# A change to a kernel

A Trainium2 kernel in Tile for eight cores. Each change is traced through the code before it is run; then its result is given, and at the end why.

## The inputs

From the reference program:

~~~python
D_MODEL = 2048
BATCH = 1
SEQ = 256
DEPTH = 1
HEAD_DIM = 64
MIX_WIDTH = D_MODEL
A_WIDTH = MIX_WIDTH // 2
B_WIDTH = MIX_WIDTH - A_WIDTH
A_HEADS = A_WIDTH // HEAD_DIM
B_Q_HEADS = B_WIDTH // HEAD_DIM
B_KV_HEADS = max(1, B_Q_HEADS // 8)
B_GROUP = B_Q_HEADS // B_KV_HEADS
KV_B_WIDTH = B_KV_HEADS * HEAD_DIM
QKV_WIDTH = 3 * A_WIDTH + B_WIDTH + 2 * KV_B_WIDTH
DILATED_PATTERNS = ((128, 1), (512, 4), (2048, 16))
SWA_WINDOW = 128
BLOCK = 128
D_FF = ((8 * D_MODEL // 3 + 255) // 256) * 256
PLE_DIM = 256
ALIBI_MAX_BIAS = 8.0
EPS = 1e-6
kernel_name = 'hybrid_dilated_swa_macaron_layer'
_drawn_inputs = setup_float32
def setup_float32(seed: int = 0) -> dict:
    key = jax.random.key(0)
    keys = jax.random.split(key, 32)
    ctr = [0]
    def nk():
        ctr[0] += 1
        return keys[ctr[0] - 1]
    def w(shape, fan_in):
        return jax.random.normal(nk(), (DEPTH,) + shape, jnp.float32) * (fan_in ** -0.5)
    def gain(n):
        return 1.0 + 0.05 * jax.random.normal(nk(), (DEPTH, n), jnp.float32)
    def small(shape, scale):
        return scale * jax.random.normal(nk(), (DEPTH,) + shape, jnp.float32)
    return {
        'x': jax.random.normal(nk(), (BATCH, SEQ, D_MODEL), jnp.float32),
        'p': jax.random.normal(nk(), (DEPTH, BATCH, SEQ, PLE_DIM), jnp.float32),
        'g_ffn1_pre': gain(D_MODEL),
        'w_ffn1_gate': w((D_MODEL, D_FF), D_MODEL),
        'w_ffn1_up': w((D_MODEL, D_FF), D_MODEL),
        'w_ffn1_down': w((D_FF, D_MODEL), D_FF),
        'g_ffn1_post': gain(D_MODEL),
        'g_mix_pre': gain(D_MODEL),
        'w_qkv': w((D_MODEL, QKV_WIDTH), D_MODEL),
        'b_qkv': small((QKV_WIDTH,), 0.02),
        'attn_sinks': small((B_KV_HEADS, B_GROUP), 1.0),
        'g_out_a': gain(A_WIDTH),
        'g_out_b': gain(B_WIDTH),
        'w_o': w((MIX_WIDTH, D_MODEL), MIX_WIDTH),
        'b_o': small((D_MODEL,), 0.02),
        'g_mix_post': gain(D_MODEL),
        'g_ffn2_pre': gain(D_MODEL),
        'w_ffn2_gate': w((D_MODEL, D_FF), D_MODEL),
        'w_ffn2_up': w((D_MODEL, D_FF), D_MODEL),
        'w_ffn2_down': w((D_FF, D_MODEL), D_FF),
        'g_ffn2_post': gain(D_MODEL),
        'g_ple_pre': gain(D_MODEL),
        'w_ple_gate': w((D_MODEL, D_MODEL), D_MODEL),
        'w_ple_proj': w((PLE_DIM, D_MODEL), PLE_DIM),
        'g_ple_post': gain(D_MODEL),
    }
def setup_float32(seed=0):
    import zlib
    import numpy as np
    out = dict(_drawn_inputs(seed))
    spreads = {}
    factors = {'g_out_b': 2.67,
     'b_o': 4.583,
     'g_ffn2_pre': 2.939,
     'g_ffn2_post': 4.181,
     'g_ple_pre': 17.917,
     'g_out_a': 3.781,
     'g_ple_post': 3.139}
    for name, (base, spread) in spreads.items():
        noise = np.random.default_rng([zlib.crc32(name.encode()), seed]).standard_normal(out[name].shape)
        drawn = base * np.exp(spread * noise) if base else spread * noise
        out[name] = jnp.asarray(drawn.astype(out[name].dtype))
    for name, factor in factors.items():
        out[name] = (out[name] * factor).astype(out[name].dtype)
    return out
def setup_inputs():
    return {k: jnp.asarray(v).astype(jnp.bfloat16) for k, v in setup_float32(0).items()}
~~~

## The kernel

This version passes the check below.

~~~python
import numpy as np
import concourse.bass as bass
from concourse import mybir
BF = mybir.dt.bfloat16
F32 = mybir.dt.float32
F32R = mybir.dt.float32r
I32 = mybir.dt.int32
ALU = mybir.AluOpType
ACT = mybir.ActivationFunctionType
AX = mybir.AxisListType
ALL = ("core_a", "core_b", "hbm")
GROUP = [list(range(8))]
D = 2048
EPS = 1e-6
MAGIC = float(0x5F3759DF)
def input_shard_spec():
    col3 = (None, None, ALL)
    own = (None, ALL)
    return {
        "w_ffn1_gate": col3, "w_ffn1_up": col3, "w_ffn1_down": col3,
        "w_ffn2_gate": col3, "w_ffn2_up": col3, "w_ffn2_down": col3,
        "w_o": col3, "w_ple_gate": col3, "w_ple_proj": col3,
        "g_ffn1_post": own, "g_mix_pre": own, "g_mix_post": own, "b_o": own,
        "g_ffn2_pre": own, "g_ffn2_post": own, "g_ple_pre": own, "g_ple_post": own,
        "g_out_a": own, "g_out_b": own,
        "attn_sinks": (None, "core_a", ("core_b", "hbm")),
    }
def tables():
    q = np.arange(128)[:, None]
    k = np.arange(128)[None, :]
    dist = np.stack([128 + q - k, q - k], axis=1)
    count = ((dist >= 0) & (dist <= 128)).astype(np.float64)
    count += (dist >= 0) & (dist % 4 == 0)
    count += (dist >= 0) & (dist % 16 == 0)
    log_a = np.where(count > 0, np.log(np.maximum(count, 1)), -1e30)
    mask_b = np.where((dist >= 0) & (dist <= 127), 0.0, -1e30)
    sub = -np.stack([log_a, mask_b], axis=1)
    c = np.arange(8)
    slopes = np.stack([2.0 ** -(c + 0.25), 2.0 ** -(c + 0.75), 2.0 ** -(c + 0.5), 2.0 ** -(c + 1.0)], axis=1)
    both = np.concatenate([dist.reshape(128, 256), sub.reshape(128, 512)], axis=1)
    return both.astype(np.float32), slopes.astype(np.float32), np.eye(128, dtype=np.float32)
class Stream:
    def __init__(self, gen, prio):
        self.gen, self.prio, self.ready, self.light = gen, prio, 0.0, False
def weave(streams):
    now = 0.0
    live = list(streams)
    cur = live[0]
    while live:
        able = [s for s in live if s.ready <= now]
        if not able:
            now = min(s.ready for s in live)
            continue
        light = [s for s in able if s.light]
        if light:
            run = min(light, key=lambda s: s.prio)
        else:
            if cur not in able:
                cur = min(able, key=lambda s: s.prio)
            run = cur
        try:
            busy, lat, at, run.light = step(next(run.gen))
        except StopIteration:
            live.remove(run)
            continue
        now += busy
        run.ready = max(now + lat, at)
def step(t):
    busy, lat, at, light = tuple(t) + (0.0, False)[len(t) - 2:]
    return busy, lat, at, light
MM = 0.0665
def kernel(tc, ins, outs):
    E = mybir.EngineType
    with tc.manual_schedule(engines={E.PE, E.DVE, E.Activation, E.Pool, E.SP}):
        build(tc, ins, outs)
def build(tc, ins, outs):
    nc = tc.nc
    V, S, PE, SP, GP = nc.vector, nc.scalar, nc.tensor, nc.sync, nc.gpsimd
    both_np, slopes_np, eye_np = tables()
    t_both = nc.inline_tensor(both_np, name="t_both")
    t_slopes = nc.inline_tensor(slopes_np, name="t_slopes")
    t_eye = nc.inline_tensor(eye_np, name="t_eye")
    with tc.sbuf_pool(name="main", bufs=1) as mp, tc.sbuf_pool(name="work", bufs=2) as wp, \
            tc.sbuf_pool(name="big", bufs=1) as bp, tc.psum_pool(name="ps", bufs=8) as pp:
        def psum(dtype=F32):
            return pp.tile([128, 512 if dtype != BF else 1024], dtype, tag="ps", name="ps")
        recent = []
        def load(out, in_, depth):
            ins_ = SP.dma_start(out=out, in_=in_)
            if len(recent) >= depth:
                tc.add_manual_dep(ins_.ins, recent[-depth].ins.name,
                                  mybir.DependencyInfo(mybir.DependencyClass.Sync, mybir.DependencyReason.DATA), reason="few loads in flight")
            recent.append(ins_)
        NEAR, FAR = 4, 3
        x_sb = mp.tile([128, 2, D], BF, tag="x_sb", name="x_sb")
        for hf in range(2):
            load(x_sb[:, hf, :], ins["x"][0, hf * 128:(hf + 1) * 128, :], 8)
        eye = mp.tile([128, 128], F32, name="eye")
        S.dma_start(out=eye[:], in_=t_eye[:, :])
        rows = mp.tile([16, 128], BF, name="rows")
        S.dma_start(out=rows[:], in_=ins["g_ffn1_pre"][0:1, :].rearrange("o (c p) -> (o c) p", p=128))
        pid_gp = GP.partition_id()
        GAINS = ("g_ffn1_post", "g_mix_pre", "g_mix_post", "b_o", "g_ffn2_pre", "g_ffn2_post", "g_ple_pre", "g_ple_post")
        wide = mp.tile([1, 8, 256], BF, name="wide")
        for i, name in enumerate(GAINS):
            S.dma_start(out=wide[0:1, i, :], in_=ins[name][0:1, :])
        NROW = 7
        rows2 = mp.tile([NROW, 128], BF, name="rows2")
        col_of = {}
        at = 0
        for name in ("g_out_a", "g_out_b"):
            S.dma_start(out=rows2[at:at + 1, :], in_=ins[name][0:1, :])
            col_of[name] = at
            at += 1
        sink_bf = mp.tile([128, 2], BF, name="sink_bf")
        S.dma_start(out=sink_bf[:], in_=ins["attn_sinks"][0, 0:1, :].to_broadcast([128, 2]))
        bq = ins["b_qkv"]
        for name, off in (("b_qa", 0), ("b_ka", 1024), ("b_va", 2048), ("b_qb", 3072)):
            GP.dma_start(out=rows2[at:at + 1, :], in_=bq[0:1, bass.ds(pid_gp * 128 + off, 128)])
            col_of[name] = at
            at += 1
        GP.dma_start(out=rows2[at:at + 1, 0:64], in_=bq[0:1, bass.ds((pid_gp // 4) * 64 + 4096, 64)])
        GP.dma_start(out=rows2[at:at + 1, 64:128], in_=bq[0:1, bass.ds((pid_gp // 4) * 64 + 4224, 64)])
        col_of["b_kvb"] = at
        slope = mp.tile([128, 4], F32, name="slope")
        GP.dma_start(out=slope[:], in_=t_slopes[bass.ds(pid_gp, 1), :].to_broadcast([128, 4]))
        GUCOLS = ((0, 256), (256, 448))
        def load_gu(n, depth):
            tiles = []
            vg = ins[f"w_ffn{n}_gate"][0].rearrange("(c p) f -> p c f", p=128)
            vu = ins[f"w_ffn{n}_up"][0].rearrange("(c p) f -> p c f", p=128)
            for g, (c0, w) in enumerate(GUCOLS):
                parts = []
                for k in range(4):
                    t = mp.tile([128, 4, 2, w], BF, tag=f"gu{g}_{k}", name=f"gu{n}_{g}_{k}")
                    load(t[:, :, 0, :], vg[:, 4 * k:4 * k + 4, c0:c0 + w], depth)
                    load(t[:, :, 1, :], vu[:, 4 * k:4 * k + 4, c0:c0 + w], depth)
                    parts.append(t)
                tiles.append(parts)
            return tiles
        def load_down(n, depth):
            v = ins[f"w_ffn{n}_down"][0].rearrange("(s r) c -> s r c", r=704)
            full = []
            for t0, nt in ((0, 2), (2, 2), (4, 1)):
                t = mp.tile([128, 8, nt, 256], BF, tag=f"wd{t0}", name=f"wd{n}_{t0}")
                for j in range(nt):
                    for sh in range(2):
                        load(t[:, 4 * sh:4 * sh + 4, j, :],
                             v[4 * sh:4 * sh + 4, (t0 + j) * 128:(t0 + j + 1) * 128, :].rearrange("s p c -> p s c"), depth)
                full.append(t)
            half = mp.tile([128, 4, 256], BF, tag="wdh", name=f"wdh{n}")
            vh = v[:, 640:704, :].rearrange("(s e) p c -> e p s c", e=2)
            load(half[0:64, :, :], vh[0], depth)
            load(half[64:128, :, :], vh[1], depth)
            return full, half
        u1_t = mp.tile([128, 4096], BF, tag="u1", name="u1")
        gu1 = load_gu(1, NEAR)
        pid_sp = SP.partition_id()
        x_own = bp.tile([128, 2, 256], BF, tag="pr1", name="x_own")
        load(x_own[:], ins["x"][0, :, bass.ds(pid_sp * 256, 256)].rearrange("(h t) c -> t h c", h=2), NEAR)
        both = bp.tile([128, 6, 128], F32, tag="sc1", name="both")
        load(both[:], t_both[:, :].rearrange("p (a k) -> p a k", k=128), NEAR)
        wd1 = load_down(1, NEAR)
        wqkv = mp.tile([128, 16, 640], BF, tag="wqkv", name="wqkv")
        vq = ins["w_qkv"][0].rearrange("(c p) f -> p c f", p=128)
        QA, KA, QB, KVB, VA = range(5)
        for i, off in ((QA, 0), (KA, 1024), (QB, 3072), (KVB, None), (VA, 2048)):
            for hk in range(2):
                ck = slice(8 * hk, 8 * hk + 8)
                if off is None:
                    load(wqkv[:, ck, i * 128:i * 128 + 64], vq[:, ck, bass.ds((pid_sp // 4) * 64 + 4096, 64)], NEAR)
                    load(wqkv[:, ck, i * 128 + 64:i * 128 + 128], vq[:, ck, bass.ds((pid_sp // 4) * 64 + 4224, 64)], NEAR)
                else:
                    load(wqkv[:, ck, i * 128:(i + 1) * 128], vq[:, ck, bass.ds(pid_sp * 128 + off, 128)], NEAR)
        wo = u1_t[:].rearrange("p (c f) -> p c f", c=16)
        p_sb = mp.tile([128, 2, 256], BF, name="p_sb")
        wpp = mp.tile([128, 2, 256], BF, name="wpp")
        later = {}
        def load_later():
            vo = ins["w_o"][0].rearrange("(c p) f -> p c f", p=128)
            for k in range(4):
                load(wo[:, 4 * k:4 * k + 4, :], vo[:, 4 * k:4 * k + 4, :], FAR)
            load(p_sb[:], ins["p"][0, 0].rearrange("(h t) c -> t h c", h=2), FAR)
            load(wpp[:], ins["w_ple_proj"][0].rearrange("(c p) f -> p c f", p=128), FAR)
            later["gu2"] = load_gu(2, FAR)
            later["wd2"] = load_down(2, FAR)
            later["wpg"] = wpg = mp.tile([128, 16, 256], BF, tag="wqkv", name="wpg")
            vp = ins["w_ple_gate"][0].rearrange("(c p) f -> p c f", p=128)
            for k in range(4):
                load(wpg[:, 4 * k:4 * k + 4, :], vp[:, 4 * k:4 * k + 4, :], FAR)
        ones_b = mp.tile([128, 512], BF, name="ones_b")
        V.memset(ones_b[:], 1.0)
        ones_r = mp.tile([128, 128], F32R, name="ones_r")
        V.memset(ones_r[:].bitcast(F32), 1.0)
        mhalf = mp.tile([128, 2], F32, name="mhalf")
        V.memset(mhalf[:], -0.5)
        eye_b = mp.tile([128, 128], BF, name="eye_b")
        V.tensor_copy(eye_b[:], eye[:])
        warm = mp.tile([128, 1], F32, name="warm")
        S.activation(warm[:], eye[:, 0:1], ACT.Exp)
        def keep_warm(n):
            pw = psum()
            for _ in range(n):
                PE.matmul(pw[:], lhsT=ones_b[:, 0:128], rhs=ones_b[:], start=True, stop=True)
        def rsqrt(ms, out):
            n = out.shape[1]
            GP.tensor_tensor(out, ms, mhalf[:, 0:n], ALU.pow)
        def bcast_rows(r, dst):
            diag = wp.tile([128, 128], F32R, name="diag")
            V.tensor_scalar(diag[:], eye[:], r, None, ALU.mult)
            yield 0.0, 0.5, 0.0, True
            pb = psum()
            PE.matmul(pb[:, 0:128], lhsT=ones_r[:], rhs=diag[:], start=True, stop=True)
            S.copy(dst, pb[:, 0:128])
        keep_warm(7)
        pre1 = mp.tile([128, 16], F32, name="pre1")
        pt = psum(BF)
        PE.transpose(pt[:, 0:16], rows[0:16, :], eye_b[0:16, 0:16])
        V.tensor_copy(pre1[:], pt[:, 0:16])
        u1 = u1_t[:].rearrange("p (h c t) -> p h c t", h=2, c=16)
        rh = [mp.tile([128, 1], F32, name=f"rh{hf}") for hf in range(2)]
        Rh = [mp.tile([128, 128], F32, name=f"Rh{hf}") for hf in range(2)]
        h2 = mp.tile([128, 2], F32, name="h2")
        bias = mp.tile([128, 4, 2, 128], F32, name="bias")
        junk = bias[:].rearrange("p h b k -> p (h b k)").bitcast(BF)
        for hf in range(2):
            for b in range(2):
                pt = psum(BF)
                ptv = pt[:].rearrange("p (c t) -> p c t", c=8)
                for j in range(8):
                    c = 8 * b + j
                    PE.transpose(ptv[:, j, :], x_sb[:, hf, c * 128:(c + 1) * 128], eye_b[:])
                V.tensor_tensor(u1[:, hf, 8 * b:8 * b + 8, :], ptv, pre1[:, 8 * b:8 * b + 8].unsqueeze(2).to_broadcast([128, 8, 128]), ALU.mult)
            S.activation(junk, x_sb[:, hf, :], ACT.Square, accum_out=h2[:, hf:hf + 1])
        def x_stats(hf):
            ms = wp.tile([128, 1], F32, name="ms")
            V.tensor_scalar(ms[:], h2[:, hf:hf + 1], 1.0 / D, EPS, ALU.mult, ALU.add)
            rsqrt(ms[:], rh[hf][:])
            yield from bcast_rows(rh[hf][:], Rh[hf][:])
        cols = mp.tile([128, NROW], F32, name="cols")
        gb = mp.tile([128, 8, 256], BF, name="gb")
        h_own = [mp.tile([128, 256], F32, name=f"h{hf}") for hf in range(2)]
        a_own = [mp.tile([128, 256], F32, name=f"a{hf}") for hf in range(2)]
        gpp = [mp.tile([128, 256], F32, name=f"gpp{k}") for k in range(3)]
        sink = mp.tile([128, 2], F32, name="sink")
        nsink = mp.tile([128, 2], F32, name="nsink")
        pT = mp.tile([128, 2, 256], BF, name="pT")
        e_sb = mp.tile([128, 2, 256], F32, name="e_sb")
        def col(name):
            c = col_of[name]
            return cols[:, c:c + 1]
        def gain(name):
            return gb[:, GAINS.index(name), :]
        def late_gains():
            pt = psum(BF)
            PE.transpose(pt[:, 0:NROW], rows2[:], eye_b[0:NROW, 0:NROW])
            V.tensor_copy(cols[:], pt[:, 0:NROW])
            for k in range(4):
                pg = psum()
                PE.matmul(pg[:], lhsT=ones_b[0:1, 0:128], rhs=wide[0:1, 2 * k:2 * k + 2, :].rearrange("o a c -> o (a c)"), start=True, stop=True)
                S.copy(gb[:, 2 * k:2 * k + 2, :], pg[:].rearrange("p (a c) -> p a c", a=2))
            for name, f in (("g_ffn1_post", 0.25), ("g_ffn2_post", 0.25), ("g_ple_post", 0.5)):
                V.tensor_scalar(gain(name), gain(name), f, None, ALU.mult)
            for k, (a, b) in enumerate((("g_ffn1_post", "g_mix_pre"), ("g_mix_post", "g_ffn2_pre"), ("g_ffn2_post", "g_ple_pre"))):
                V.tensor_tensor(gpp[k][:], gain(a), gain(b), ALU.mult)
        def late_h():
            for hf in range(2):
                V.tensor_copy(h_own[hf][:], x_own[:, hf, :])
                V.tensor_tensor(a_own[hf][:], x_own[:, hf, :], gain("g_mix_pre"), ALU.mult)
        def late_bias():
            for h in range(4):
                a = 2 + 2 * (h // 2)
                V.scalar_tensor_tensor(bias[:, h], both[:, 0:2, :], slope[:, h:h + 1], both[:, a:a + 2, :], ALU.mult, ALU.add)
            V.tensor_copy(sink[:], sink_bf[:])
            V.tensor_scalar(nsink[:], sink[:], -1.0, None, ALU.mult)
        def late_e():
            pt = psum(BF)
            ptv = pt[:, 0:512].rearrange("p (m t) -> p m t", m=2)
            for m in range(2):
                for hf in range(2):
                    PE.transpose(ptv[:, m, hf * 128:(hf + 1) * 128], p_sb[:, hf, m * 128:(m + 1) * 128], eye_b[:])
            S.copy(pT[:], ptv)
            for hf in range(2):
                pe = psum()
                for c in range(2):
                    PE.matmul(pe[:, 0:256], lhsT=pT[:, c, hf * 128:(hf + 1) * 128], rhs=wpp[:, c, :], start=(c == 0), stop=(c == 1))
                S.copy(e_sb[:, hf, :], pe[:, 0:256])
        hb = [[
            mp.tile([128, 8, 2, 128], BF, name=f"hb0_{hf}"),
            mp.tile([128, 8, 2, 128], BF, name=f"hb1_{hf}"),
            mp.tile([128, 8, 128], BF, name=f"hb2_{hf}"),
            mp.tile([128, 8, 128], BF, name=f"hb3_{hf}"),
        ] for hf in range(2)]
        ub = [mp.tile([128, 8, 2, 128], BF, name=f"ub{hf}") for hf in range(2)]
        ob = [hb[hf][0] for hf in range(2)]
        fb_all = mp.tile([128, 2, 8, 256], BF, tag="x_sb", name="fb_all")
        fb = [fb_all[:, hf] for hf in range(2)]
        sb1 = [[mp.tile([128, 8], F32, name=f"sb1_{k}_{hf}") for hf in range(2)] for k in range(3)]
        sb2 = [[mp.tile([128, 8, 2], F32, name=f"sb2_{k}_{hf}") for hf in range(2)] for k in range(3)]
        sbo = [mp.tile([128, 8, 2], F32, name=f"sbo{hf}") for hf in range(2)]
        sbp = [mp.tile([128, 8], F32, name=f"sbp{hf}") for hf in range(2)]
        shared = hb[0] + hb[1] + ub + [fb_all] + sum(sb1, []) + sum(sb2, []) + sbo + sbp
        state = {}
        def send(dst, src, pattern):
            cc = state["cc"]
            sem = state["sems"].pop(0)
            inc = cc.remote_dma_broadcast_einops(dst, src, remote_sem=sem, repeat=pattern)
            cc.wait_inc(sem, inc, acquire=[dst])
        mixes = {}
        GU_AT = ((8.2, 9.8, 11.4, 13.0), (15.7, 18.5, 21.2, 24.0))
        def mix_tail(n, gu):
            if n not in mixes:
                mixes[n] = []
                for k in range(4):
                    t = mp.tile([128, 4, 2, 64], BF, tag=f"mix{k}", name=f"mix{n}_{k}")
                    V.tensor_copy(t[:], gu[1][k][:, :, :, 384:448])
                    mixes[n].append(t)
            return mixes[n]
        def gate_up(n, gu, ucol, hf):
            R = Rh[hf]
            for g in range(3):
                if g < 2:
                    mix = None
                    regs = [(lambda c, gate=gate, i=i, g=g: gu[g][c // 4][:, c % 4, gate, i * 128:(i + 1) * 128]) for gate in range(2) for i in range(2)]
                else:
                    mix = mix_tail(n, gu)
                    regs = [(lambda c, gate=gate: gu[1][c // 4][:, c % 4, gate, 256:384]) for gate in range(2)]
                    regs.append(lambda c: mix[c // 4][:, c % 4, :, :].rearrange("p a k -> p (a k)"))
                bank = psum()
                for c in range(16):
                    if n == 1 and g < 2 and c % 4 == 0:
                        yield 0.0, 0.0, GU_AT[g][c // 4]
                    for k, w in enumerate(regs):
                        PE.matmul(bank[:, k * 128:(k + 1) * 128], lhsT=w(c), rhs=ucol(c), start=(c == 0 and k == 0), stop=(c == 15), skip_group_check=True)
                    if c % 2 and c < 15:
                        yield 2 * len(regs) * MM, 0.0
                if g == 1:
                    mix_tail(n, gu)
                if n == 1 and g == 0:
                    yield 2 * len(regs) * MM, 0.0
                    yield from x_stats(hf)
                else:
                    yield 2 * len(regs) * MM, 0.0
                if g < 2:
                    Rb = R[:].unsqueeze(1).to_broadcast([128, 2, 128])
                    bv = bank[:].rearrange("p (g i t) -> p g i t", g=2, i=2)
                    tt = wp.tile([128, 2, 128], F32, name="tt")
                    th = wp.tile([128, 2, 128], F32, name="th")
                    V.tensor_tensor(tt[:], bv[:, 0], Rb, ALU.mult)
                    S.activation(th[:], tt[:], ACT.Tanh, scale=0.5)
                    w_ = wp.tile([128, 2, 128], F32, name="w_")
                    V.tensor_tensor(w_[:], bv[:, 1], Rb, ALU.mult)
                    V.scalar_tensor_tensor(tt[:], th[:], 1.0, tt[:], ALU.add, ALU.mult)
                    src = wp.tile([128, 2, 128], BF, name="hsrc")
                    V.tensor_tensor(src[:], tt[:], w_[:], ALU.mult)
                    send(hb[hf][g][:], src[:], "R p i t -> S p R i t")
                else:
                    bv = bank[:, 0:384].rearrange("p (k t) -> p k t", k=3)
                    tt = bp.tile([128, 3, 128], F32, tag=f"tt3{hf}", name="tt3")
                    V.tensor_tensor(tt[:], bv, R[:].unsqueeze(1).to_broadcast([128, 3, 128]), ALU.mult)
                    th = wp.tile([128, 2, 128], F32, name="th")
                    S.activation(th[:, 0, :], tt[:, 0, :], ACT.Tanh, scale=0.5)
                    S.activation(th[0:64, 1, :], tt[0:64, 2, :], ACT.Tanh, scale=0.5)
                    up = wp.tile([64, 128], F32, name="uph")
                    S.copy(up[:], tt[64:128, 2, :])
                    s3 = wp.tile([128, 2, 128], F32, name="w_")
                    src = wp.tile([128, 2, 128], BF, name="hsrc")
                    V.scalar_tensor_tensor(s3[:, 0, :], th[:, 0, :], 1.0, tt[:, 0, :], ALU.add, ALU.mult)
                    V.tensor_tensor(src[:, 0, :], s3[:, 0, :], tt[:, 1, :], ALU.mult)
                    send(hb[hf][2][:], src[:, 0, :], "R p t -> S p R t")
                    V.scalar_tensor_tensor(s3[0:64, 1, :], th[0:64, 1, :], 1.0, tt[0:64, 2, :], ALU.add, ALU.mult)
                    V.tensor_tensor(src[0:64, 1, :], s3[0:64, 1, :], up[:], ALU.mult)
                    send(hb[hf][3][0:64, :, :], src[0:64, 1, :], "R p t -> S p R t")
                if n == 1 and g == 2 and hf == 0:
                    late_h()
                    late_bias()
                if n == 1 and g == 0 and hf == 1:
                    late_gains()
        def down(wd, hf, out):
            full, half = wd
            pf = psum()
            order = []
            for g in range(2):
                for s in range(8):
                    for i in range(2):
                        order.append((full[g][:, s, i, :], hb[hf][g][:, s, i, :]))
            for s in range(8):
                order.append((full[2][:, s, 0, :], hb[hf][2][:, s, :]))
            for s in range(4):
                order.append((half[:, s, :], hb[hf][3][:, 2 * s, :]))
            for k, (w, h) in enumerate(order):
                if k == 32:
                    pair = hb[hf][3][:].rearrange("p (s e) t -> p s e t", e=2)
                    V.tensor_copy(pair[64:128, :, 0, :], pair[0:64, :, 1, :])
                PE.matmul(pf[:, 0:256], lhsT=h, rhs=w, start=(k == 0), stop=(k == len(order) - 1))
                if k % 4 == 3:
                    yield 8 * MM, 0.0
            out.append(pf[:, 0:256])
        def transition(k, f, fscale, post, pre, nxt, hf):
            h, a = h_own[hf], a_own[hf]
            st = wp.tile([128, 1], F32, name="st")
            st2 = wp.tile([128, 2], F32, name="st2")
            jk = wp.tile([128, 256], BF, name="jk")
            fg = wp.tile([128, 256], F32, name="fg")
            b = wp.tile([128, 256], F32, name="b")
            S.activation(jk[:], f, ACT.Square, scale=fscale, accum_out=st[:])
            send(sb1[k][hf][:].unsqueeze(2), st[:], "R p f -> S p R f")
            V.tensor_tensor(fg[:], f, gain(post), ALU.mult)
            V.tensor_tensor(b[:], f, gpp[k][:], ALU.mult)
            S.activation(jk[:], fg[:], ACT.Square, accum_out=st2[:, 1:2])
            jk2 = wp.tile([128, 256], BF, name="jk2")
            V.tensor_tensor_reduce(jk2[:], h[:], fg[:], 2.0, 0.0, ALU.mult, ALU.add, st2[:, 0:1])
            send(sb2[k][hf][:], st2[:], "R p f -> S p R f")
            yield 0.0, 1.6, 0.0, True
            ms = wp.tile([128, 1], F32, name="ms")
            V.tensor_scalar(ms8(), sb1[k][hf][:], 1.0 / D, EPS / 8, ALU.mult, ALU.add, accum_out=ms[:])
            rf = wp.tile([128, 1], F32, name="rf")
            rsqrt(ms[:], rf[:])
            u = wp.tile([128, 256], BF, name="u")
            V.scalar_tensor_tensor(u[:], b[:], rf[:], a[:], ALU.mult, ALU.add)
            yield 0.0, 1.6, 0.0, True
            pt = psum(BF)
            for m in range(2):
                PE.transpose(pt[:, m * 128:(m + 1) * 128], u[:, m * 128:(m + 1) * 128], eye_b[:])
            uT = wp.tile([128, 2, 128], BF, name="uT")
            S.copy(uT[:], pt[:, 0:256].rearrange("p (m t) -> p m t", m=2))
            send(ub[hf][:], uT[:], "R p m t -> S p R m t")
            sm = wp.tile([128, 2], F32, name="sm")
            V.tensor_reduce(sm[:], sb2[k][hf][:].rearrange("p r f -> p f r"), AX.X, ALU.add)
            t1 = wp.tile([128, 1], F32, name="t1")
            V.scalar_tensor_tensor(t1[:], sm[:, 1:2], rf[:], sm[:, 0:1], ALU.mult, ALU.add)
            V.scalar_tensor_tensor(h[:], fg[:], rf[:], h[:], ALU.mult, ALU.add)
            V.scalar_tensor_tensor(h2[:, hf:hf + 1], t1[:], rf[:], h2[:, hf:hf + 1], ALU.mult, ALU.add)
            ms2 = wp.tile([128, 1], F32, name="ms")
            V.tensor_scalar(ms2[:], h2[:, hf:hf + 1], 1.0 / D, EPS, ALU.mult, ALU.add)
            rsqrt(ms2[:], rh[hf][:])
            if nxt is not None:
                V.tensor_tensor(a[:], h[:], gain(nxt), ALU.mult)
                yield 0.13, 1.6, 0.0, True
                yield from bcast_rows(rh[hf][:], Rh[hf][:])
                yield 0.07, 0.4
            else:
                yield 0.13, 2.5
        kaT = mp.tile([128, 256], BF, name="kaT")
        kbT = mp.tile([128, 256], BF, name="kbT")
        va = mp.tile([128, 2, 128], BF, name="va")
        vb = mp.tile([128, 2, 64], BF, name="vb")
        AT = {QA: 41.0, KA: 44.0, QB: 47.0, KVB: 50.0, VA: 53.5}
        def attention(hf, out):
            tok = slice(hf * 128, (hf + 1) * 128)
            uv = ub[hf][:].rearrange("p r m t -> p (r m) t")
            Rb = Rh[hf][:].unsqueeze(1).to_broadcast([128, 2, 128])
            nb = hf + 1
            nk = 128 * nb
            bl = bias[:, :, 2 - nb:2, :].rearrange("p h b k -> p h (b k)")
            qT = wp.tile([128, 2, 128], BF, name="qT")
            sc = bp.tile([128, 4, nk], F32, tag=f"sc{hf}", name="sc")
            pr = bp.tile([128, 4, nk], BF, tag=f"pr{hf}", name="pr")
            prT = bp.tile([128, 4, nb, 128], BF, tag=f"prT{hf}", name="prT")
            mneg = wp.tile([128, 4], F32, name="mneg")
            es = wp.tile([128, 2], F32, name="es")
            den = wp.tile([128, 4], F32, name="den")
            rden = wp.tile([128, 4], F32, name="rden")
            def proj(dst, i):
                yield 0.0, 0.0, AT[i]
                for c in range(16):
                    PE.matmul(dst, lhsT=wqkv[:, c, i * 128:(i + 1) * 128], rhs=uv[:, c, :], start=(c == 0), stop=(c == 15))
                    if c % 4 == 3:
                        yield 4 * MM, 0.0
            def scores(ab, kT):
                for j in range(2):
                    r = slice(64 * j, 64 * j + 64)
                    h = 2 * ab + j
                    ps = psum()
                    PE.matmul(ps[:, 0:nk], lhsT=qT[r, ab, :], rhs=kT[r, 0:nk], start=True, stop=True)
                    first = 1e30 if ab == 0 else nsink[:, j:j + 1]
                    V.tensor_tensor_reduce(sc[:, h, :], ps[:, 0:nk], bl[:, h, :], 1.0, first, ALU.add, ALU.min, mneg[:, h:h + 1])
                    S.activation(pr[:, h, :], sc[:, h, :], ACT.Exp, bias=mneg[:, h:h + 1], scale=-1.0, accum_out=den[:, h:h + 1])
                    if ab:
                        S.activation(es[:, j:j + 1], sink[:, j:j + 1], ACT.Exp, bias=mneg[:, h:h + 1])
                yield 0.2, 0.0
            def divide(ab):
                hh = slice(2 * ab, 2 * ab + 2)
                if ab:
                    V.tensor_tensor(den[:, hh], den[:, hh], es[:], ALU.add)
                V.reciprocal(rden[:, hh], den[:, hh])
                for h in (2 * ab, 2 * ab + 1):
                    V.tensor_scalar(pr[:, h, :], pr[:, h, :], rden[:, h:h + 1], None, ALU.mult)
            def turn(ab):
                hh = slice(2 * ab, 2 * ab + 2)
                pt = psum(BF)
                ptv = pt[:, 0:2 * nk].rearrange("p (h b q) -> p h b q", h=2, b=nb)
                for j in range(2):
                    for b in range(nb):
                        PE.transpose(ptv[:, j, b, :], pr[:, 2 * ab + j, b * 128:(b + 1) * 128], eye_b[:])
                S.copy(prT[:, hh], ptv)
            def values(ab, po):
                for j in range(2):
                    for b in range(nb):
                        vv = va[:, b, 64 * j:64 * j + 64] if ab == 0 else vb[:, b, :]
                        PE.matmul(po[64 * j:64 * j + 64, 0:128], lhsT=vv, rhs=prT[:, 2 * ab + j, b, :], start=(b == 0), stop=(b == nb - 1))
            while hf == 1 and "keys" not in later:
                yield 0.0, 0.1
            pa = psum()
            yield from proj(pa[:, 0:128], QA)
            yield from proj(pa[:, 128:256], KA)
            ta = wp.tile([128, 2, 128], F32, name="tt")
            V.tensor_tensor(ta[:], pa[:, 0:256].rearrange("p (a t) -> p a t", a=2), Rb, ALU.mult)
            V.tensor_scalar(qT[:, 0, :], ta[:, 0, :], col("b_qa"), -0.125, ALU.add, ALU.mult)
            S.activation(kaT[:, tok], ta[:, 1, :], ACT.Identity, bias=col("b_ka"))
            pb = psum()
            yield from proj(pb[:, 0:128], QB)
            yield from scores(0, kaT)
            yield from proj(pb[:, 128:256], KVB)
            tb = wp.tile([128, 2, 128], F32, name="th")
            V.tensor_tensor(tb[:], pb[:, 0:256].rearrange("p (a t) -> p a t", a=2), Rb, ALU.mult)
            kc = col("b_kvb")
            S.activation(kbT[0:64, tok], tb[0:64, 1, :], ACT.Identity, bias=kc[0:64])
            S.activation(kbT[64:128, tok], tb[0:64, 1, :], ACT.Identity, bias=kc[0:64])
            V.tensor_scalar(qT[:, 1, :], tb[:, 0, :], col("b_qb"), -0.125, ALU.add, ALU.mult)
            vbT = wp.tile([128, 128], BF, name="vbT")
            V.tensor_scalar(vbT[64:128, :], tb[64:128, 1, :], kc[64:128], None, ALU.add)
            divide(0)
            yield 0.0, 0.0, AT[VA] if hf == 0 else 0.0
            pv = psum()
            for c in range(16):
                if c == 8:
                    yield from scores(1, kbT)
                PE.matmul(pv[:, 0:128], lhsT=uv[:, c, :], rhs=wqkv[:, c, VA * 128:VA * 128 + 128], start=(c == 0), stop=(c == 15))
            S.activation(va[:, hf, :], pv[:, 0:128], ACT.Copy, scale=rh[hf][:])
            pt = psum(BF)
            PE.transpose(pt[:, 0:64], vbT[64:128, :], eye_b[64:128, 64:128])
            turn(0)
            V.tensor_copy(vb[:, hf, :], pt[:, 0:64])
            later["keys"] = True
            divide(1)
            yield 1.3, 0.8, 0.0, True
            po = [psum(), psum()]
            values(0, po[0])
            turn(1)
            yield 0.4, 0.5, 0.0, True
            values(1, po[1])
            og = wp.tile([128, 2, 128], BF, name="og")
            V.tensor_scalar(og[:, 0, :], po[0][:, 0:128], col("b_va"), col("g_out_a"), ALU.add, ALU.mult)
            V.tensor_scalar(og[:, 1, :], po[1][:, 0:128], col("g_out_b"), None, ALU.mult)
            send(ob[hf][:], og[:], "R p m t -> S p R m t")
            q = wp.tile([128, 2, 128], BF, name="oq")
            S.activation(q[:, 0, :], po[0][:, 0:128], ACT.Square, bias=col("b_va"))
            S.activation(q[:, 1, :], po[1][:, 0:128], ACT.Square)
            yield 0.3, 1.1, 0.0, True
            ps = psum()
            for j in range(2):
                PE.matmul(ps[:, j:j + 1], lhsT=q[:, j, :], rhs=ones_b[:, 0:1], start=True, stop=True)
            st = wp.tile([128, 2], F32, name="ost")
            V.tensor_copy(st[:], ps[:, 0:2])
            send(sbo[hf][:], st[:], "R p f -> S p R f")
            yield 0.1, 1.6
            ms = wp.tile([128, 2], F32, name="oms")
            for j in range(2):
                V.tensor_scalar(ms8(), sbo[hf][:, :, j], 1.0 / 1024, EPS / 8, ALU.mult, ALU.add, accum_out=ms[:, j:j + 1])
            ro = wp.tile([128, 2], F32, name="ro")
            rsqrt(ms[:], ro[:])
            pw = psum()
            for a in range(2):
                for s in range(8):
                    PE.matmul(pw[:, a * 256:(a + 1) * 256], lhsT=ob[hf][:, s, a, :], rhs=wo[:, a * 8 + s, :], start=(s == 0), stop=(s == 7))
                yield 16 * MM, 0.0
            f = wp.tile([128, 256], F32, name="f")
            V.scalar_tensor_tensor(f[:], pw[:, 256:512], ro[:, 1:2], gain("b_o"), ALU.mult, ALU.add)
            V.scalar_tensor_tensor(f[:], pw[:, 0:256], ro[:, 0:1], f[:], ALU.mult, ALU.add)
            out.append(f[:])
            yield 0.0, 0.9
        def ms8():
            jk = wp.tile([128, 8], F32, name="ms8")
            return jk[:]
        def ple(hf):
            tok = slice(hf * 128, (hf + 1) * 128)
            uv = ub[hf][:].rearrange("p r m t -> p (r m) t")
            rhh = wp.tile([128, 1], F32, name="rhh")
            V.tensor_scalar(rhh[:], rh[hf][:], 0.5, None, ALU.mult)
            pg = psum()
            for c in range(16):
                PE.matmul(pg[:, 0:256], lhsT=uv[:, c, :], rhs=later["wpg"][:, c, :], start=(c == 0), stop=(c == 15))
                if c % 4 == 3:
                    yield 8 * MM, 0.0
            th = wp.tile([128, 256], F32, name="th")
            S.activation(th[:], pg[:, 0:256], ACT.Tanh, scale=rhh[:])
            pr = wp.tile([128, 256], F32, name="tt")
            V.scalar_tensor_tensor(pr[:], th[:], 1.0, e_sb[:, hf, :], ALU.add, ALU.mult)
            st = wp.tile([128, 1], F32, name="st")
            jk = wp.tile([128, 256], BF, name="jk")
            S.activation(jk[:], pr[:], ACT.Square, scale=0.5, accum_out=st[:])
            send(sbp[hf][:].unsqueeze(2), st[:], "R p f -> S p R f")
            V.tensor_tensor(pr[:], pr[:], gain("g_ple_post"), ALU.mult)
            yield 0.0, 2.4, 0.0, True
            ms = wp.tile([128, 1], F32, name="ms")
            V.tensor_scalar(ms8(), sbp[hf][:], 1.0 / D, EPS / 8, ALU.mult, ALU.add, accum_out=ms[:])
            r = wp.tile([128, 1], F32, name="rf")
            rsqrt(ms[:], r[:])
            o = wp.tile([128, 256], BF, name="u")
            V.scalar_tensor_tensor(o[:], pr[:], r[:], h_own[hf][:], ALU.mult, ALU.add)
            send(fb[hf], o[:], "R p f -> S p R f")
            SP.dma_start(out=outs[0][0, tok, :], in_=fb[hf].rearrange("p r f -> p (r f)"))
            yield 0.0, 3.0
        def half(hf):
            yield from gate_up(1, gu1, lambda c: u1[:, hf, c, :], hf)
            if hf == 1:
                load_later()
            yield 0.0, 3.0
            pf = []
            yield from down(wd1, hf, pf)
            yield from transition(0, pf[0], 0.5, "g_ffn1_post", "g_mix_pre", "g_ffn2_pre", hf)
            f = []
            yield from attention(hf, f)
            if hf == 0:
                late_e()
            yield from transition(1, f[0], 1.0, "g_mix_post", "g_ffn2_pre", "g_ple_pre", hf)
            uv = ub[hf][:].rearrange("p r m t -> p (r m) t")
            yield from gate_up(2, later["gu2"], lambda c: uv[:, c, :], hf)
            yield 0.0, 3.0
            pf = []
            yield from down(later["wd2"], hf, pf)
            yield from transition(2, pf[0], 0.5, "g_ffn2_post", "g_ple_pre", None, hf)
            yield from ple(hf)
        with tc.collective(replica_groups=GROUP, shared_outs=[t[:] for t in shared], sems=48) as cc:
            state["cc"], state["sems"] = cc, list(cc.sems)
            weave([Stream(half(0), 0), Stream(half(1), 1)])
~~~

## The check

Each version is built for the chip and then run in the instruction-level simulator with its race detector on. The run must end, and the outputs must be finite and agree with the reference within bounds. A version can fail by a data race, a semaphore race, a deadlock, NaN or inf, wrong values, a read of memory that it has not written, or a refusal by the build. The simulator fills memory that was never written with NaN and refuses most reads of bytes that still belong to an earlier tile. Tile gives a tile its slot at its first write; tiles of one tag take their slots in the order in which the code first writes them, while other ready work may be reordered; a deadlock over slots is found when the kernel is built. The race detector takes semaphore waits and drains, with what follows from them, as order. Queue order serves between TensorE's matmuls and transposes, except in the row-tile case below; on another engine it does not order a compute instruction's write after an earlier compute instruction's read, whatever the distance. It also counts as data races, when nothing orders them, two engines on one PSUM bank and 32-partition quadrant, reads included; two matmuls from different row tiles of one tiling mode into one bank and quadrant; and two Pool instructions in which different Q7 cores both read or both write the same 16 partitions, the cores being counted from each operand's start partition. A wait on an engine's compute instruction covers its earlier compute instructions. Most reads of SBUF or PSUM bytes last written under another tensor's name are refused, padding included.

## Change 1, to the kernel above

~~~diff
--- before.py
+++ after.py
@@ -25,20 +25,9 @@
         "g_out_a": own, "g_out_b": own,
         "attn_sinks": (None, "core_a", ("core_b", "hbm")),
     }
-def tables():
-    q = np.arange(128)[:, None]
-    k = np.arange(128)[None, :]
-    dist = np.stack([128 + q - k, q - k], axis=1)
-    count = ((dist >= 0) & (dist <= 128)).astype(np.float64)
-    count += (dist >= 0) & (dist % 4 == 0)
-    count += (dist >= 0) & (dist % 16 == 0)
-    log_a = np.where(count > 0, np.log(np.maximum(count, 1)), -1e30)
-    mask_b = np.where((dist >= 0) & (dist <= 127), 0.0, -1e30)
-    sub = -np.stack([log_a, mask_b], axis=1)
+def slopes_table():
     c = np.arange(8)
-    slopes = np.stack([2.0 ** -(c + 0.25), 2.0 ** -(c + 0.75), 2.0 ** -(c + 0.5), 2.0 ** -(c + 1.0)], axis=1)
-    both = np.concatenate([dist.reshape(128, 256), sub.reshape(128, 512)], axis=1)
-    return both.astype(np.float32), slopes.astype(np.float32), np.eye(128, dtype=np.float32)
+    return np.stack([2.0 ** -(c + 0.25), 2.0 ** -(c + 0.75), 2.0 ** -(c + 0.5), 2.0 ** -(c + 1.0)], axis=1).astype(np.float32)
 class Stream:
     def __init__(self, gen, prio):
         self.gen, self.prio, self.ready, self.light = gen, prio, 0.0, False
@@ -76,10 +65,7 @@
 def build(tc, ins, outs):
     nc = tc.nc
     V, S, PE, SP, GP = nc.vector, nc.scalar, nc.tensor, nc.sync, nc.gpsimd
-    both_np, slopes_np, eye_np = tables()
-    t_both = nc.inline_tensor(both_np, name="t_both")
-    t_slopes = nc.inline_tensor(slopes_np, name="t_slopes")
-    t_eye = nc.inline_tensor(eye_np, name="t_eye")
+    t_slopes = nc.inline_tensor(slopes_table(), name="t_slopes")
     with tc.sbuf_pool(name="main", bufs=1) as mp, tc.sbuf_pool(name="work", bufs=2) as wp, \
             tc.sbuf_pool(name="big", bufs=1) as bp, tc.psum_pool(name="ps", bufs=8) as pp:
         def psum(dtype=F32):
@@ -95,10 +81,10 @@
         x_sb = mp.tile([128, 2, D], BF, tag="x_sb", name="x_sb")
         for hf in range(2):
             load(x_sb[:, hf, :], ins["x"][0, hf * 128:(hf + 1) * 128, :], 8)
-        eye = mp.tile([128, 128], F32, name="eye")
-        S.dma_start(out=eye[:], in_=t_eye[:, :])
         rows = mp.tile([16, 128], BF, name="rows")
         S.dma_start(out=rows[:], in_=ins["g_ffn1_pre"][0:1, :].rearrange("o (c p) -> (o c) p", p=128))
+        dist = wp.tile([128, 2, 128], I32, name="tt")
+        GP.iota(dist[:], pattern=[[-128, 2], [-1, 128]], base=128, channel_multiplier=1)
         pid_gp = GP.partition_id()
         GAINS = ("g_ffn1_post", "g_mix_pre", "g_mix_post", "b_o", "g_ffn2_pre", "g_ffn2_post", "g_ple_pre", "g_ple_post")
         wide = mp.tile([1, 8, 256], BF, name="wide")
@@ -133,8 +119,10 @@
                 parts = []
                 for k in range(4):
                     t = mp.tile([128, 4, 2, w], BF, tag=f"gu{g}_{k}", name=f"gu{n}_{g}_{k}")
-                    load(t[:, :, 0, :], vg[:, 4 * k:4 * k + 4, c0:c0 + w], depth)
-                    load(t[:, :, 1, :], vu[:, 4 * k:4 * k + 4, c0:c0 + w], depth)
+                    step_c = 4 if w == 256 else 2
+                    for c in range(0, 4, step_c):
+                        for i, src in enumerate((vg, vu)):
+                            load(t[:, c:c + step_c, i, :], src[:, 4 * k + c:4 * k + c + step_c, c0:c0 + w], depth)
                     parts.append(t)
                 tiles.append(parts)
             return tiles
@@ -156,22 +144,19 @@
         u1_t = mp.tile([128, 4096], BF, tag="u1", name="u1")
         gu1 = load_gu(1, NEAR)
         pid_sp = SP.partition_id()
-        x_own = bp.tile([128, 2, 256], BF, tag="pr1", name="x_own")
-        load(x_own[:], ins["x"][0, :, bass.ds(pid_sp * 256, 256)].rearrange("(h t) c -> t h c", h=2), NEAR)
-        both = bp.tile([128, 6, 128], F32, tag="sc1", name="both")
-        load(both[:], t_both[:, :].rearrange("p (a k) -> p a k", k=128), NEAR)
         wd1 = load_down(1, NEAR)
         wqkv = mp.tile([128, 16, 640], BF, tag="wqkv", name="wqkv")
         vq = ins["w_qkv"][0].rearrange("(c p) f -> p c f", p=128)
         QA, KA, QB, KVB, VA = range(5)
         for i, off in ((QA, 0), (KA, 1024), (QB, 3072), (KVB, None), (VA, 2048)):
-            for hk in range(2):
-                ck = slice(8 * hk, 8 * hk + 8)
-                if off is None:
+            for hk in range(4):
+                ck = slice(4 * hk, 4 * hk + 4)
+                if off is not None:
+                    load(wqkv[:, ck, i * 128:(i + 1) * 128], vq[:, ck, bass.ds(pid_sp * 128 + off, 128)], NEAR)
+                elif hk % 2:
+                    ck = slice(4 * hk - 4, 4 * hk + 4)
                     load(wqkv[:, ck, i * 128:i * 128 + 64], vq[:, ck, bass.ds((pid_sp // 4) * 64 + 4096, 64)], NEAR)
                     load(wqkv[:, ck, i * 128 + 64:i * 128 + 128], vq[:, ck, bass.ds((pid_sp // 4) * 64 + 4224, 64)], NEAR)
-                else:
-                    load(wqkv[:, ck, i * 128:(i + 1) * 128], vq[:, ck, bass.ds(pid_sp * 128 + off, 128)], NEAR)
         wo = u1_t[:].rearrange("p (c f) -> p c f", c=16)
         p_sb = mp.tile([128, 2, 256], BF, name="p_sb")
         wpp = mp.tile([128, 2, 256], BF, name="wpp")
@@ -194,10 +179,32 @@
         V.memset(ones_r[:].bitcast(F32), 1.0)
         mhalf = mp.tile([128, 2], F32, name="mhalf")
         V.memset(mhalf[:], -0.5)
+        both = bp.tile([128, 6, 128], F32, tag="sc1", name="both")
+        df, sub_a, sub_b = both[:, 0:2, :], both[:, 2:4, :], both[:, 4:6, :]
+        eye = mp.tile([128, 128], F32, name="eye")
         eye_b = mp.tile([128, 128], BF, name="eye_b")
-        V.tensor_copy(eye_b[:], eye[:])
+        V.tensor_copy(df, dist[:])
+        V.tensor_scalar(eye_b[:], df[:, 1, :], 0.0, None, ALU.is_equal)
+        V.tensor_scalar(eye[:], df[:, 1, :], 0.0, None, ALU.is_equal)
+        low = wp.tile([128, 2, 128], I32, name="th")
+        cnt = wp.tile([128, 2, 128], F32, name="w_")
+        V.tensor_single_scalar(low[:], dist[:], 3, ALU.bitwise_and)
+        V.tensor_scalar(cnt[:], low[:], 0, None, ALU.is_equal)
+        V.tensor_single_scalar(low[:], dist[:], 15, ALU.bitwise_and)
+        V.scalar_tensor_tensor(cnt[:], low[:], 0.0, cnt[:], ALU.is_equal, ALU.add)
+        V.scalar_tensor_tensor(cnt[:], df, 128.0, cnt[:], ALU.is_le, ALU.add)
+        V.scalar_tensor_tensor(cnt[:], df, 0.0, cnt[:], ALU.is_ge, ALU.mult)
+        V.tensor_scalar(sub_a, cnt[:], 0.0, 1e30, ALU.is_equal, ALU.mult)
+        part = wp.tile([128, 2, 128], F32, name="th")
+        for c in (2, 3):
+            V.tensor_scalar(part[:], cnt[:], float(c), -float(np.log(c)), ALU.is_equal, ALU.mult)
+            V.tensor_tensor(sub_a, sub_a, part[:], ALU.add)
+        V.tensor_scalar(sub_b, df, 0.0, 1e30, ALU.is_lt, ALU.mult)
+        V.tensor_scalar(part[:], df, 127.0, 1e30, ALU.is_gt, ALU.mult)
+        V.tensor_tensor(sub_b, sub_b, part[:], ALU.add)
         warm = mp.tile([128, 1], F32, name="warm")
-        S.activation(warm[:], eye[:, 0:1], ACT.Exp)
+        S.activation(warm[:], mhalf[:, 0:1], ACT.Exp)
+        pid_act = S.partition_id()
         def keep_warm(n):
             pw = psum()
             for _ in range(n):
@@ -222,7 +229,8 @@
         Rh = [mp.tile([128, 128], F32, name=f"Rh{hf}") for hf in range(2)]
         h2 = mp.tile([128, 2], F32, name="h2")
         bias = mp.tile([128, 4, 2, 128], F32, name="bias")
-        junk = bias[:].rearrange("p h b k -> p (h b k)").bitcast(BF)
+        gb = mp.tile([128, 8, 256], BF, name="gb")
+        junk = gb[:].rearrange("p a c -> p (a c)")
         for hf in range(2):
             for b in range(2):
                 pt = psum(BF)
@@ -238,7 +246,6 @@
             rsqrt(ms[:], rh[hf][:])
             yield from bcast_rows(rh[hf][:], Rh[hf][:])
         cols = mp.tile([128, NROW], F32, name="cols")
-        gb = mp.tile([128, 8, 256], BF, name="gb")
         h_own = [mp.tile([128, 256], F32, name=f"h{hf}") for hf in range(2)]
         a_own = [mp.tile([128, 256], F32, name=f"a{hf}") for hf in range(2)]
         gpp = [mp.tile([128, 256], F32, name=f"gpp{k}") for k in range(3)]
@@ -265,8 +272,8 @@
                 V.tensor_tensor(gpp[k][:], gain(a), gain(b), ALU.mult)
         def late_h():
             for hf in range(2):
-                V.tensor_copy(h_own[hf][:], x_own[:, hf, :])
-                V.tensor_tensor(a_own[hf][:], x_own[:, hf, :], gain("g_mix_pre"), ALU.mult)
+                S.copy(h_own[hf][:], x_sb[:, hf, bass.ds(pid_act * 256, 256)])
+                V.tensor_tensor(a_own[hf][:], h_own[hf][:], gain("g_mix_pre"), ALU.mult)
         def late_bias():
             for h in range(4):
                 a = 2 + 2 * (h // 2)
@@ -398,6 +405,7 @@
             out.append(pf[:, 0:256])
         def transition(k, f, fscale, post, pre, nxt, hf):
             h, a = h_own[hf], a_own[hf]
+            last = k == 2 and hf == 1
             st = wp.tile([128, 1], F32, name="st")
             st2 = wp.tile([128, 2], F32, name="st2")
             jk = wp.tile([128, 256], BF, name="jk")
@@ -411,7 +419,9 @@
             jk2 = wp.tile([128, 256], BF, name="jk2")
             V.tensor_tensor_reduce(jk2[:], h[:], fg[:], 2.0, 0.0, ALU.mult, ALU.add, st2[:, 0:1])
             send(sb2[k][hf][:], st2[:], "R p f -> S p R f")
-            yield 0.0, 1.6, 0.0, True
+            if last:
+                keep_warm(4)
+            yield 0.0, 2.4, 0.0, True
             ms = wp.tile([128, 1], F32, name="ms")
             V.tensor_scalar(ms8(), sb1[k][hf][:], 1.0 / D, EPS / 8, ALU.mult, ALU.add, accum_out=ms[:])
             rf = wp.tile([128, 1], F32, name="rf")
@@ -440,6 +450,8 @@
                 yield from bcast_rows(rh[hf][:], Rh[hf][:])
                 yield 0.07, 0.4
             else:
+                if last:
+                    keep_warm(6)
                 yield 0.13, 2.5
         kaT = mp.tile([128, 256], BF, name="kaT")
         kbT = mp.tile([128, 256], BF, name="kbT")
@@ -547,29 +559,31 @@
             q = wp.tile([128, 2, 128], BF, name="oq")
             S.activation(q[:, 0, :], po[0][:, 0:128], ACT.Square, bias=col("b_va"))
             S.activation(q[:, 1, :], po[1][:, 0:128], ACT.Square)
-            yield 0.3, 1.1, 0.0, True
+            yield 0.3, 0.8, 0.0, True
             ps = psum()
             for j in range(2):
                 PE.matmul(ps[:, j:j + 1], lhsT=q[:, j, :], rhs=ones_b[:, 0:1], start=True, stop=True)
             st = wp.tile([128, 2], F32, name="ost")
             V.tensor_copy(st[:], ps[:, 0:2])
             send(sbo[hf][:], st[:], "R p f -> S p R f")
-            yield 0.1, 1.6
+            yield 0.1, 2.2, 0.0, True
             ms = wp.tile([128, 2], F32, name="oms")
             for j in range(2):
                 V.tensor_scalar(ms8(), sbo[hf][:, :, j], 1.0 / 1024, EPS / 8, ALU.mult, ALU.add, accum_out=ms[:, j:j + 1])
             ro = wp.tile([128, 2], F32, name="ro")
             rsqrt(ms[:], ro[:])
+            yield 0.0, 0.4
             pw = psum()
             for a in range(2):
                 for s in range(8):
                     PE.matmul(pw[:, a * 256:(a + 1) * 256], lhsT=ob[hf][:, s, a, :], rhs=wo[:, a * 8 + s, :], start=(s == 0), stop=(s == 7))
-                yield 16 * MM, 0.0
+                    if s % 4 == 3:
+                        yield 8 * MM, 0.0
             f = wp.tile([128, 256], F32, name="f")
             V.scalar_tensor_tensor(f[:], pw[:, 256:512], ro[:, 1:2], gain("b_o"), ALU.mult, ALU.add)
             V.scalar_tensor_tensor(f[:], pw[:, 0:256], ro[:, 0:1], f[:], ALU.mult, ALU.add)
             out.append(f[:])
-            yield 0.0, 0.9
+            yield 0.0, 0.3, 0.0, True
         def ms8():
             jk = wp.tile([128, 8], F32, name="ms8")
             return jk[:]
~~~

### Trace

1. The hunks, in order.
 - `tables()` becomes `slopes_table()`; the DRAM tables `t_both` and `t_eye` go.
 - `dist`, I32 [128,2,128], work tag "tt", is written by `GP.iota`.
 - `load_gu` splits the 448-wide loads by two chunks.
 - `x_own` (tag "pr1") and the load of `both` go; the `wqkv` loads are split by four.
 - `both`, `eye` and `eye_b` are computed on the Vector engine, with `low`/`part` (tag "th") and `cnt` (tag "w_"). `warm` reads `mhalf`; `pid_act` is new.
 - `junk` moves from `bias` to `gb`.
 - `late_h` reads `x_sb` on the Scalar engine.
 - `transition` gains `keep_warm(4)` and `keep_warm(6)`; yields change there and in `attention`.

2. The iota gives 128 + p - 128b - k. Block 0 is 128+q-k and block 1 is q-k, as in the old table. `V.tensor_copy(df, dist[:])` converts integers of at most 255 in size, which fp32 holds exactly. Block 1 is zero exactly on the diagonal, so both identities are right.

3. Is the count right? `dist & 3` and `dist & 15` are zero exactly for multiples of 4 and 16, negatives included. Adding `df <= 128` and multiplying by `df >= 0` gives the old count. At dist = 0 it is 3; at 130 it is 0; at 132 it is 1; at 144 it is 2; at -16 it is 0. `sub_a` is then 1e30, 0, -log 2 or -log 3, which equals `-log_a`. `sub_b` is 1e30 below 0 or above 127, never both. The Trainium skill says bitwise operations pass raw bits and take an immediate as a raw 32-bit pattern; the integer literals 3 and 15 fit that. The encoding by the builder is not printed, and nothing shown speaks against it. The values hold.

4. Do the scratch tags collide? In "th", `low` takes one slot and `part` the other. `part` is written three times under one tile. `dist` holds one "tt" slot until the second `bitwise_and`, which precedes every gate tile in Vector program order. `both` is 6*128*4 = 3072 bytes in "sc1", under the 4096 bytes of `sc` for hf=1. All six blocks are written before `late_bias`, and the hf=1 `sc` comes after it.

5. Loads. For w = 448, c = 0 and 2 with i = 0 and 1 fill all four chunks of both gates. For w = 256 there is one pass with c = 0. In `wqkv`, the four slices cover 0:16; the KVB slices fire at hk=1 (0:8) and hk=3 (8:16). Coverage is complete.

6. `junk` is 8*256 = 2048 bf16 columns, the width of `x_sb[:, hf, :]`. `gb` is rewritten in full by the four `S.copy` of `late_gains`, under the same tile. Could `late_h` read `gain("g_mix_pre")` before that, and so read squares? The yields up to there are unchanged, so the woven order is the old one, where `late_h` already needed `late_gains` before it. This closes.

7. `late_h` now holds `S.copy(h_own[hf][:], x_sb[:, hf, bass.ds(pid_act * 256, 256)])`. The columns are right: core c takes 256c to 256c+255 of each token half, as `x_own` did. The operand is SBUF bf16 into fp32, legal for the Scalar engine.

8. Who owns the bytes of `x_sb` then? `fb_all = mp.tile([128, 2, 8, 256], BF, tag="x_sb", ...)` shares that tag in pool `main`, which has one buffer. `fb_all` is in `shared`, and `tc.collective(... shared_outs=[t[:] for t in shared] ...)` opens before `weave`. Before the change the last readers of `x_sb` were the top transposes and the `Square`, all ahead of this line. Now a reader comes after it, inside `weave`.

9. When is `fb_all` first claimed? One reading is its `send` in `ple`, far after `late_h`; then the slot is free and the order holds. The other reading is the entry: shared outputs named there are handed to the peers, which may write them once they are told that they are ready, so the entry has to hold every slot. A shared output whose slot is not yet owned cannot be declared ready. The code of the entry is not printed.

10. The second reading, run forward. Readiness waits for the release of `x_sb`, hence for both `S.copy` of `late_h`. Those are traced after the four sends of hf=0's first gate_up and behind its Tanh instructions. `hsrc` has two slots. The sends at g=0 for hf=0 and hf=1 take both, and neither finishes until the peers are ready. The `hsrc` write at g=1 waits on such a send; the Vector queue stops; the later Tanh and `S.copy` wait behind it. Every core is in the same place, so the cycle closes: `fb_all` slot, `x_sb` release, `S.copy`, Vector, `hsrc`, send, readiness. A slot cycle is found when the kernel is built.

11. The remaining places. `keep_warm(4)` comes after the Vector reads of `f` are traced, and its bank is written by the Tensor engine alone, in queue order, and never read. The send count is unchanged, so the 48 semaphores suffice. `ro` lives across the new `yield 0.0, 0.4`; with one per stream, two slots suffice. Splitting the `pw` loop changes no start or stop flag: each group has s=0 to s=7 on its own columns. The second group's start clears the bank's written-bits only after the first group has finished, and clears no data.

12. Weighing. The values, loads and scratch tags close. The riskiest access is the late read of `x_sb`, whose slot belongs next to a shared output declared at the collective's entry. If the entry claims the slot, the cycle of step 10 holds on every schedule. If `fb_all` is claimed only at its send, the version passes. The listing of `fb_all` in `shared_outs` favours the entry slightly, so the forecast is a slot deadlock, with a pass nearly as likely.

Verdict before the run: it deadlocks (chance of passing: 46 in 100).

### Result

The version deadlocked.

~~~text
concourse.bass_interp.DeadlockException: Deadlock detected!
Tile fb_all_329 (needed by I-351, InstRemoteDMABroadcastHostgenTriggerAnt from kernel.py::639) is waiting for a slot of tag 'x_sb' of pool 'main' (bufs=1); all of that tag's slots are held by x_sb_108.
If the tiles on a line above must be live at the same time, raise bufs= for their tag or give some of them another tag.
Core 0, ins I-352, InstRegisterAlu from kernel.py::639 deadlocked waiting for instruction I-351, InstRemoteDMABroadcastHostgenTriggerAnt from kernel.py::639 to start in instruction I-352
Core 0, ins I-453, InstTensorTensor from kernel.py::214 deadlocked waiting for instruction I-352, InstRegisterAlu from kernel.py::639 to start in instruction I-453
Core 0, ins I-455, InstTensorScalarPtr from kernel.py::217 deadlocked waiting for instruction I-453, InstTensorTensor from kernel.py::214 to complete in instruction I-455
Core 0, ins I-465, InstMatmult from kernel.py::220 deadlocked waiting for instruction I-455, InstTensorScalarPtr from kernel.py::217 to complete in instruction I-465
Core 0, ins I-466, InstTensorCopy from kernel.py::221 deadlocked waiting for instruction I-465, InstMatmult from kernel.py::220 to complete in instruction I-466
Core 0, ins I-469, InstTensorTensor from kernel.py::356 deadlocked waiting for instruction I-466, InstTensorCopy from kernel.py::221 to complete in instruction I-469
Core 0, ins I-469, InstTensorTensor from kernel.py::356 deadlocked waiting for instruction I-455, InstTensorScalarPtr from kernel.py::217 to start in instruction I-469
Core 0, ins I-470, InstActivation from kernel.py::357 deadlocked waiting for instruction I-469, InstTensorTensor from kernel.py::356 to complete in instruction I-470
Core 0, ins I-470, InstActivation from kernel.py::357 deadlocked waiting for instruction I-466, InstTensorCopy from kernel.py::221 to start in instruction I-470
Core 0, ins I-472, InstTensorTensor from kernels/tile_own_019e8
~~~

## Trying a fix

Steps 8 to 10 found this: `fb_all_329`, needed at entry by I-351, waits for `x_sb_108`, which `late_h` still reads. The printed waits close sooner than `hsrc`: Pool I-453, `rsqrt`, sits behind I-352 and stalls I-469. The message is cut. Both copies must precede the collective's entry.

~~~diff
--- before.py
+++ after.py
@@ -248,4 +248,6 @@
         cols = mp.tile([128, NROW], F32, name="cols")
         h_own = [mp.tile([128, 256], F32, name=f"h{hf}") for hf in range(2)]
+        for hf in range(2):
+            S.copy(h_own[hf][:], x_sb[:, hf, bass.ds(pid_act * 256, 256)])
         a_own = [mp.tile([128, 256], F32, name=f"a{hf}") for hf in range(2)]
         gpp = [mp.tile([128, 256], F32, name=f"gpp{k}") for k in range(3)]
@@ -273,5 +275,4 @@
         def late_h():
             for hf in range(2):
-                S.copy(h_own[hf][:], x_sb[:, hf, bass.ds(pid_act * 256, 256)])
                 V.tensor_tensor(a_own[hf][:], h_own[hf][:], gain("g_mix_pre"), ALU.mult)
         def late_bias():
~~~

The two copies need only `x_sb` and `pid_act`, both ready before the entry, so `x_sb` is released without `rsqrt` or any send. `h_own` has its own tiles, so no space is added, and `a_own` still waits for `late_gains`. What remains is what the deadlock may have hidden: the immediates 3 and 15 in the bitwise masks, the register-held column offset, and the changed yields. Each looks sound, so a pass is likely. Chance of passing: 87 in 100.

The patched version passed the check.

The pass confirms that the slot cycle is gone and that the masks, column offset and changed yields stay within the check; no hunk was tested alone, and the patched version was not run on a chip. The patch cures the fault for the check. It gives up only the copies' late place in `weave`. "Both copies must precede" is too strong: with `late_h` reading `x_own`, as before the change, no reader of `x_sb` stands behind the entry either. No other shared output reuses an earlier tile's tag.

## Why change 1 failed

The rule, borne out by the message, is that a collective's entry needs the slots of its shared outputs, so every reader of an earlier tile in such a slot has to be able to finish without anything that waits on the entry. Before the change `x_own` fed `late_h`, and every reader of `x_sb` was issued ahead of the entry. With the change, the copies of `late_h` stand in the Scalar queue behind I-470, the `Tanh` that the printed waits lead back to I-351. The message is cut before it reaches the copies, so this last link is read from the order of the code.

On a chip. The build stops while the instructions are being ordered, so no program exists and nothing reaches a chip.

The trace in hindsight. The forecast was right, and steps 8 and 9 lead to the cause. Step 10 ends in the right outcome by a false route: "`hsrc` write at g=1 waits on such a send; the Vector queue stops". The Pool `rsqrt` of `x_stats` already waits behind the entry's trigger, so the first `tt` product stops before any `hsrc` write. Step 9's open reading is settled in favour of the entry, and step 12's "a pass nearly as likely" falls with it. Step 11's conclusion on sends holds: they recount to 42 against 48 semaphores. The pass of the patched version bears out that nothing else in the change failed the check.

To carry over. When a change adds a later read of a tile whose tag and single slot are reused by a shared output of `tc.collective`, check that this read can finish without anything that waits on the collective's entry, since the entry needs the slot. Issuing it ahead of the entry, as the patch does, is one way; a tag of its own or another buffer for the shared output is another, if available SBUF allows.
